# A change to a kernel

A Trainium2 kernel in raw Bass. Each change is traced through the code before it is run; then its result is given, and at the end why.

## The inputs

From the reference program:

~~~python
D_MODEL = 1024
BATCH = 1
SEQ = 256
DEPTH = 2
CHUNK = 64
Q_BLOCK = 128
HEAD_DIM = 64
FOX_HEADS = 8
FOX_DIM = FOX_HEADS * HEAD_DIM
GLA_HEADS = 4
GLA_DK = 64
GLA_DV = 128
GLA_QK = GLA_HEADS * GLA_DK
GLA_V = GLA_HEADS * GLA_DV
GLA_RANK = 16
GLA_TAU = 16.0
MIX_WIDTH = FOX_DIM + GLA_V
IN_COLS = 3 * FOX_DIM + FOX_HEADS + 2 * GLA_QK + 2 * GLA_V + GLA_RANK
S5_GROUP = 16
S5_GROUPS = D_MODEL // S5_GROUP
S5_STATE = 64
D_FF = 2816
N_EXPERTS = 8
TOP_K = 2
EXPERT_FF = 2816
N_EVEN = (DEPTH + 1) // 2
N_ODD = DEPTH // 2
EPS = 1e-6
N_MIXERS = 2
D_PLE = 256
RMS_EPS = 1e-6
SSD_EXPAND = 2
SSD_D_INNER = SSD_EXPAND * D_MODEL
SSD_HEAD_DIM = 64
SSD_HEADS = SSD_D_INNER // SSD_HEAD_DIM
SSD_GROUPS = 8
SSD_D_STATE = 128
SSD_CONV = 5
SSD_CHUNK = 128
SSD_BC = SSD_GROUPS * SSD_D_STATE
SSD_CONV_DIM = SSD_D_INNER + 4 * SSD_BC
SSD_IN_DIM = SSD_D_INNER + SSD_CONV_DIM + 2 * SSD_HEADS
GRID_W = 64
NA_HEAD_DIM = 64
NA_HEADS = D_MODEL // NA_HEAD_DIM
NA_WIN_ROWS = 8
def setup_inputs(seed=0):
    out = dict(first_inputs(seed))
    for name, value in second_inputs(seed + 1).items():
        if name != "x":
            out[name + "_2"] = value
    return out
def setup_inputs(seed=0):
    import zlib
    import numpy as np
    out = dict(_drawn_inputs(seed))
    spreads = {}
    factors = {'e_gla_b2': 8.0,
     'e_gla_norm': 3.807,
     'o_norm_mix': 6.099,
     'o_mod_mix_b': 3.305,
     'o_lam_re': 64.0,
     'o_log_dt': 2.887,
     'o_b_re': 3.283,
     'o_c_re': 2.778,
     'o_c_im': 3.23,
     'ffn1_norm_2': 4.876,
     'mix_norm_2': 2.843,
     'ffn2_norm_2': 7.508,
     'ple_norm_2': 58.613,
     'ple_post_norm_2': 44.857,
     'ssd_d_2': 64.0,
     'ssd_norm_2': 3.977,
     'na_q_norm_2': 28.363,
     'na_k_norm_2': 28.62,
     'na_rpb_2': 64.0,
     'ssd_conv_b_2': 5.815}
    for name, (base, spread) in spreads.items():
        noise = np.random.default_rng([zlib.crc32(name.encode()), seed]).standard_normal(out[name].shape)
        drawn = base * np.exp(spread * noise) if base else spread * noise
        out[name] = __import__('jax').numpy.asarray(drawn.astype(out[name].dtype))
    for name, factor in factors.items():
        out[name] = (out[name] * factor).astype(out[name].dtype)
    return out
~~~

## The kernel

This version passes the check below. Parts that the changes do not touch are left out, as marked.

~~~python
import math
from contextlib import ExitStack
# ... lines 3 to 8 stand in the diff
ACT = mybir.ActivationFunctionType
P = 128
D = 1024
T = 256
FF = 2816
KD = D // P
KF = FF // P
COLS = 256
SETS = 3
GU_UNITS = FF // COLS
DN_UNITS = D // COLS
# ... lines 20 to 22 left out
STAGE_UNITS = dict(
# ... lines 24 to 27 left out
class Unit:
    def __init__(self, c, v=0):
        self.c, self.v, self.r = c, v, c % SETS
    def at(self, d):
        return self.v * SETS + (self.c + d)
    def full(self):
        return self.v * 16 + 16 * (self.c // SETS + 1)
class Tally:
    def __init__(self, sem):
        self.sem, self.n, self.v = sem, 0, 0
    def up(self, ins):
        ins.then_inc(self.sem, 1)
        self.n += 1
    def wait(self, eng):
        eng.wait_ge(self.sem, self.v + self.n)
def program(nc, A, out, stages=ORDER, dump=None):
    base, n_units = {}, 0
    for name in stages:
        base[name] = n_units
        n_units += STAGE_UNITS[name]
# ... lines 48 to 68 stand in the diff
    counts = sb("counts", [1, E_EXP], I32)
    qn_col = sb("qn_col", [P, 1])
    row_max = sb("row_max", [P, 2, 2])
# ... lines 72 to 78 stand in the diff
    halves = sb("halves", [P, P])
    causal = sb("causal", [P, 3, P])
    upper = sb("upper", [P, 3, P])
    lower = sb("lower", [P, 3, P])
    vrows = sb("vrows", [P, 5, P])
    vc = sb("vc", [P, 5, P])
    mods = sb("mods", [P, 4, 24])
    gains = sb("gains", [P, 4, KD])
    c_raw_cols = sb("c_raw_cols", [P, KD])
    csil = sb("csil", [P, KD])
    small = sb("small", [P, 128])
    banks = [ctx.enter_context(nc.psum_tensor(f"bank{i}", [P, 512], F32)) for i in range(8)]
    bank_sum, bank_x = banks[7], banks[6]
    slot_full = [sem(f"slot_full{i}") for i in range(2 * SETS)]
    unit_done = sem("unit_done")
    evac = sem("evac")
    silu_ready = sem("silu_ready")
    sq_ready, sum_ready, std_ready, h_ready = (sem(s) for s in ("sq_ready", "sum_ready", "std_ready", "h_ready"))
    x_ready = sem("x_ready")
    scaled = sem("scaled")
    const_ready = sem("const_ready")
    vec_in = sem("vec_in")
    x_in, c_in = sem("x_in"), sem("c_in")
    x_tr = sem("x_tr")
    vec_tr = sem("vec_tr")
    vec_ready = sem("vec_ready")
    csil_ready = sem("csil_ready")
    mod_ready = sem("mod_ready")
    mod_dve = sem("mod_dve")
    mod_pool = sem("mod_pool")
    out_tr, out_cp, out_done = sem("out_tr"), sem("out_cp"), sem("out_done")
    cols_in = sem("cols_in")
    (prm_in, s5_dt, s5_expo, s5_mag, s5_red, s5_sin, s5_rows, s5_tr, s5_cols, range_ready, sin_ready, tab_ready, raw_in,
     b_zero, b_exp, c_exp, bc_tr, bc_cp) = (sem(n) for n in (
        "prm_in", "s5_dt", "s5_expo", "s5_mag", "s5_red", "s5_sin", "s5_rows", "s5_tr", "s5_cols", "range_ready",
        "sin_ready", "tab_ready", "raw_in", "b_zero", "b_exp", "c_exp", "bc_tr", "bc_cp"))
    bu_ready, bu_turned, turned, scanned, back_c, w_ready, w_used, y_ready, y_read, y_gelu, glu_sig = (
        sem(n) for n in ("bu_ready", "bu_turned", "turned", "scanned", "back_c", "w_ready", "w_used", "y_ready", "y_read",
                         "y_gelu", "glu_sig"))
    (logit_ready, tok_tr, tok_cp, gap_ready, gap_exp, mask_ready, pos_ready, routed, pick_ready, pick_tr, pick_cp, gathered,
     gather_cp, scattered, scatter_read) = (sem(n) for n in (
        "logit_ready", "tok_tr", "tok_cp", "gap_ready", "gap_exp", "mask_ready", "pos_ready", "routed", "pick_ready",
        "pick_tr", "pick_cp", "gathered", "gather_cp", "scattered", "scatter_read"))
    (dt_x, dt_soft, dt_ready, a_exp, dt_tr, dt_cols, pads, conv_in, conv_done, xs_ready, xs_tr, xdt_ready, cb_ready, cb_masked,
     rows_ready, rows_read, seg_ready, decay_exp, weights_f, weights_b, pair_ready, pair_read, y_gated, y_sq, y_sum, y_std,
     y_normed) = (sem(n) for n in (
# ... lines 125 to 127 left out
    rpb_in, qk_raw, qk_sq, qk_sum, qk_std, qk_ready = (
        sem(n) for n in ("rpb_in", "qk_raw", "qk_sq", "qk_sum", "qk_std", "qk_ready"))
    down_freed = sem("down_freed")
    p_in, p_tr, p_cp, post_sq, post_sum, post_std = (sem(n) for n in ("p_in", "p_tr", "p_cp", "post_sq", "post_sum", "post_std"))
    gate_x = sem("gate_x")
    gate_w = sem("gate_w")
    decay_ps, decay_x, soft_ready = sem("decay_ps"), sem("decay_x"), sem("soft_ready")
    cum_ready = sem("cum_ready")
    key_raw, key_exp, key_ready, key_used = sem("key_raw"), sem("key_exp"), sem("key_ready"), sem("key_used")
    query_raw, query_exp, query_ready = sem("query_raw"), sem("query_exp"), sem("query_ready")
    gla_scores, gla_masked, gla_out, gla_sq, gla_sum, gla_std, gla_done = (
# ... lines 139 to 144 stand in the diff
        for i in idx:
            a = a[i]
        return a.rearrange("(k p) m -> p k m", p=P)
    ROWS = [
# ... lines 149 to 154 left out
    for t, rows in enumerate(ROWS):
# ... lines 156 to 165 left out
        for half in range(2):
            vec_loads.append((vrows[row:row + 1, 1, 64 * half:64 * half + 64], A[name]))
    taps = A["ssd_conv_w_2"][0].rearrange("t (j q) -> (t j) q", q=P)
    for half in range(2):
# ... lines 170 to 176 left out
    NORMS = {}
# ... lines 178 to 188 left out
    H_BEFORE = {name: n - (name != "final" and "final" in NORMS and n > NORMS["final"][0])
                for name, (n, _, _) in NORMS.items()}
    def x_whole():
        at, now, nx = {}, (x_ready, 1), 1
        before = dict(even_in="em", even_ffn="ef", s5_in="om", moe="of", final="final", ffn1_0="ffn1_0", ssd_in="mix_0",
                      ffn2_0="ffn2_0", ple_0="ple_0", ffn1_1="ffn1_1", na_in="mix_1", ffn2_1="ffn2_1", ple_1="ple_1")
        for s in stages:
            if s in before:
                at[before[s]] = now
            if s == "moe":
                now = (scatter_read, 1 + 4 * E_EXP)
            if s in ("even_out", "even_ffn", "s5_out", "ffn1_0", "ssd_out", "ffn2_0", "ffn1_1", "na_out", "ffn2_1"):
                now = (evac, base[s] + STAGE_UNITS[s])
            if s in ("final", "ple_0", "ple_1"):
                nx += 1
                now = (x_ready, nx)
# ... lines 205 to 212 stand in the diff
            loops = count // SETS
            with eng.Fori(0, loops) as it:
                for c in range(SETS):
                    body(Unit(first + c, it + outer), it * SETS + c)
            done = loops * SETS
        for c in range(done, count):
            body(Unit(first + c, outer), c)
    def area(first, n, width=T):
        return arena[:, first * T:(first + n) * T].rearrange("p (k t) -> p k t", t=width)
    has = lambda name: name in stages
    EPS_COL, FB_COL, DTB_COL, ALOG_COL = 0, 1, 2, 3
    COL_LOADS = [(small[0:8, FB_COL:FB_COL + 1], A["e_fox_fb"].rearrange("a n -> n a"))]
    COL_LOADS += [(small[32 * d:32 * d + 32, c:c + 1], A[n][0, d:d + 1, :].rearrange("a n -> n a"))
# ... lines 226 to 253 left out
    NS = 32
# ... lines 255 to 280 left out
    ssd_seg = [[flat2(area(48, 6)), flat2(area(54, 6))], [flat2(hT[:, 0:6, :]), flat2(act[:, 16:22, :])]]
    ssd_cb = [[t[:, 3 * P * d:3 * P * (d + 1)] for d in range(2)] for t in (std, rs)]
    ssd_x = [[flat2(sq[:, 4 * b + 2 * d:4 * b + 2 * d + 2, :]).rearrange("p (s f) -> p s f", s=2) for d in range(2)] for b in range(2)]
# ... lines 284 to 287 left out
    d_rows = sb("d_rows", [16, P + 2])
    conv_buf = silu_g[:, :, :].rearrange("p r t -> p (r t)")[:, 0:4 * 260].rearrange("p (j t) -> p j t", t=260)
    na_q, na_k, na_v = area(0, 8), area(8, 8), area(16, 8, D)
    na_bias = flat2(area(24, 24)).rearrange("p (h r c) -> p h r c", h=16, c=64)
# ... lines 292 to 297 stand in the diff
    ffn_mod_parts = lambda i: sq[:, 2 * i:2 * i + 2, :]
    EF_AT = {1: 0, 2: 1, 3: 2, 6: 3, 7: 4, 8: 5}
    ef_bank = lambda i: (bank_x, bank_sum)[i % 2]
    def mod_weights(name):
        return A[name][0].rearrange("(p k) m -> p k m", p=P)
    def mod_in_ffn(eng, first, gate_up, modulation, down, early=lambda *a: None):
        def both(layer, u, i, *mod):
            early(*mod)
            layer(u, i)
            modulation(*mod)
        gate_up(Unit(first), 0)
        with eng.Fori(0, 2) as it:
            for c in range(3):
                both(gate_up, Unit(first + 1 + 2 * c, it * 2), it * 3 + (c + 1), Unit(first + 2 + 2 * c, it * 2), 0, it * 3 + c, c)
        n = first + 13
        for c in range(3):
            both(gate_up, Unit(n + 2 * c), 7 + c, Unit(n + 1 + 2 * c), 1, c, c)
        n += 6
        gate_up(Unit(n), 10)
        for i in range(3):
            both(down, Unit(n + 1 + 2 * i), i, Unit(n + 2 + 2 * i), 1, 3 + i, i)
        down(Unit(n + 7), 3)
# ... lines 320 to 326 left out
    with nc.Block() as block:
        @block.sync
        def _(sp):
            sp.dma_start(c_raw_cols[:, :], A["c"].rearrange("a (p k) -> p (a k)", p=P)).then_inc(c_in, 16)
            sp.dma_start(sq[:, :, :].rearrange("p k t -> p (k t)").rearrange("p (a d) -> p a d", a=2),
                         A["x"][0].rearrange("(a p) d -> p a d", p=P)).then_inc(x_in, 16)
            def load(u, s, src):
                kk, m = src.shape[1], src.shape[2]
                sp.dma_start(slot(u, s, kk)[:, :, 0:m], src).then_inc(slot_full[2 * u.r + s], 16)
            for dst, src in COL_LOADS:
                sp.dma_start(dst, src).then_inc(cols_in, 16)
            sp.dma_start(gla_w2[:, :], A["e_gla_w2"][0]).then_inc(cols_in, 16)
            sp.dma_start(d_rows[:, P:P + 2], A["ssd_d_2"].rearrange("a (j g) -> j (a g)", g=2)).then_inc(cols_in, 16)
            sp.dma_start(router[:, :, :], w3("o_router", 0)).then_inc(cols_in, 16)
            if has("s5_prep"):
                for n, name in enumerate(("o_lam_re", "o_lam_im")):
                    sp.dma_start(prm(n), A[name][0].rearrange("(i g) q -> i (g q)", g=2)).then_inc(prm_in, 16)
                sp.dma_start(prm(2, 2), A["o_log_dt"].rearrange("a (i g) -> i (a g)", g=2)).then_inc(prm_in, 16)
            def freed(u):
                if u.c >= SETS or not isinstance(u.v, int):
                    sp.wait_ge(unit_done, u.at(1 - SETS))
            def columns(stage, w, count=None, first=0, col0=0):
                def body(u, i):
                    freed(u)
                    for s in range(2):
                        load(u, s, w[:, :, bass.ds(i * (2 * COLS) + (col0 + s * COLS), COLS)])
                repeat(sp, base[stage] + first, count or STAGE_UNITS[stage], body)
            def rows_halved_unit(u, w, i):
                half = w.shape[1] // 2
# ... lines 356 to 361 left out
            def even_ffn():
                def gate_up(u, i):
                    freed(u)
                    for s, name in enumerate(("e_ffn_gate", "e_ffn_up")):
                        load(u, s, w3(name, 0)[:, :, bass.ds(i * COLS, COLS)])
                def modulation(u, which, i, place):
                    freed(u)
                    for s in range(2):
                        load(u, s, mod_weights(("o_mod_mix_w", "o_mod_ffn_w")[which])[:, :, bass.ds(i * (2 * COLS) + s * COLS, COLS)])
                mod_in_ffn(sp, base["even_ffn"], gate_up, modulation,
                           lambda u, i: rows_halved_unit(u, w3("e_ffn_down", 0), i))
            def ffn(stage, w_gate, w_up, w_down):
                def body(u, i):
                    freed(u)
                    for s, w in enumerate((w_gate, w_up)):
                        load(u, s, w[:, :, bass.ds(i * COLS, COLS)])
                repeat(sp, base[stage], GU_UNITS, body)
                rows_halved(base[stage] + GU_UNITS, w_down, DN_UNITS)
            def ffn2(stage, name, i):
                gu = w3(f"{name}_w_gu_2", i)
                ffn(stage, gu[:, :, 0:FF], gu[:, :, FF:2 * FF], w3(f"{name}_w_down_2", i))
            MODW = dict(mod_em="e_mod_mix_w", mod_ef="e_mod_ffn_w")
            for stage in stages:
# ... lines 385 to 399 left out
                if stage == "moe":
                    first = base[stage]
                    kinds = [A[n][0].rearrange("e (k p) m -> e p k m", p=P) for n in ("o_exp_gate", "o_exp_up", "o_exp_down")]
                    with sp.Fori(0, E_EXP) as e:
                        def expert_columns(n, col, rows=slice(0, KF)):
                            return kinds[n][bass.ds(e, 1), :, rows, col].rearrange("a p k m -> p (a k) m")
                        def body(u, i):
                            freed(u)
                            for s in range(2):
                                load(u, s, expert_columns(s, bass.ds(i * COLS, COLS), slice(0, KD)))
                        repeat(sp, first, GU_UNITS, body, outer=e * 5)
                        for i in range(DN_UNITS):
                            u = Unit(first + GU_UNITS + i, e * 5)
                            freed(u)
                            sp.sem_inc(down_freed, 1)
                            for s in range(2):
                                load(u, s, expert_columns(2, slice(i * COLS, (i + 1) * COLS), slice(11 * s, 11 * s + 11)))
# ... lines 417 to 422 left out
                    columns(stage, w, 16, first=1)
                if stage == "ssd_out":
                    rows_halved(base[stage], w3("ssd_w_out_2", 0), 4)
                if stage == "na_in":
# ... lines 427 to 440 stand in the diff
                    columns(stage, w3("ple_w_gate_2", int(stage[4])), 2)
                    columns(stage, w3("ple_w_proj_2", int(stage[4])), 2, first=2)
            sp.wait_ge(cols_in, 16 * (len(COL_LOADS) + 3))
            if has("moe"):
                sp.wait_ge(down_freed, E_EXP * DN_UNITS)
            sp.wait_ge(out_cp, 4)
            sp.dma_start(out[0].rearrange("(a p) d -> p a d", p=P),
                         sq[:, :, :].rearrange("p k t -> p (k t)").rearrange("p (a d) -> p a d", a=2)).then_inc(out_done, 16)
            sp.wait_ge(out_done, 16)
# ... lines 450 to 574 left out
        def _(pe):
            mm = nc.tensor.matmul
# ... lines 577 to 592 left out
            def banks_free(u):
                if u.c >= SETS or not isinstance(u.v, int):
                    pe.wait_ge(evac, u.at(1 - SETS))
            def wide(u, kk, rhs, ready=None, n=T):
                banks_free(u)
                for s in range(2):
                    pe.wait_ge(slot_full[2 * u.r + s], u.full())
                    w = slot(u, s, kk)
                    for t in range(2):
                        for k in range(kk):
                            if ready and s == t == 0:
                                ready(k)
                            i = mm(banks[2 * u.r + s][:, t * n:(t + 1) * n], w[:, k, t * P:(t + 1) * P], rhs(k),
                                   start=(k == 0), stop=(k == kk - 1))
                i.then_inc(unit_done, 1)
            def tokens_first(u, kk, lhs, width=COLS):
                banks_free(u)
                for s in range(2):
                    pe.wait_ge(slot_full[2 * u.r + s], u.full())
# ... lines 612 to 615 left out
                i.then_inc(unit_done, 1)
            def deep(u, kk, rhs, ready=None):
                banks_free(u)
                for s in range(2):
                    pe.wait_ge(slot_full[2 * u.r + s], u.full())
                for t in range(2):
                    for k in range(kk):
                        s, j = divmod(k, kk // 2)
                        if ready and t == 0:
                            ready(k)
                        i = mm(banks[2 * u.r][:, t * T:(t + 1) * T], slot(u, s, kk // 2)[:, j, t * P:(t + 1) * P], rhs(k),
                               start=(k == 0), stop=(k == kk - 1))
                i.then_inc(unit_done, 1)
            def norm(name):
                n = NORMS[name][0]
                pe.wait_ge(sq_ready, n + 1)
                for k in range(KD):
                    i = mm(bank_sum[:, 0:T], ones[:, 0:P], sq[:, k, :], start=(k == 0), stop=(k == KD - 1))
                i.then_inc(sum_ready, 1)
            def h_of(name):
                n = H_BEFORE[name]
                return lambda k: pe.wait_ge(h_ready, KD * n + k + 1)
            def h(k):
                return hT[:, k, :]
            def mod_sums(u, parts, bank):
# ... lines 641 to 644 left out
                i.then_inc(unit_done, 1)
# ... lines 646 to 651 left out
            def mod_ef(i):
                u = Unit(base["mod_ef"] + i)
                pe.wait_ge(mod_pool, 2 * (i + 1))
                pe.wait_ge(evac, base["mod_ef"] + max(i - 1, 0))
                mod_sums(u, ef_parts(i), ef_bank(i))
            def even_ffn():
                norm("ef")
                first = base["even_ffn"]
                ready = h_of("ef")
                def modulation(u, which, i, place):
                    banks_free(u)
                    pe.wait_ge(mod_dve, (i + (6 * which + 7)) * MOD_STEPS)
                    mod_sums(u, ffn_mod_parts(place), banks[2 * u.r])
                def hidden(k):
                    pe.wait_ge(evac, first + max(k // 2 * 2, 1))
                mod_in_ffn(pe, first, lambda u, i: wide(u, KD, h, ready if u.c == first else None), modulation,
# ... lines 668 to 684 stand in the diff
                    if h >= 2:
                        pe.wait_ge(score_max, g - 1)
                    bank = banks[h % 2]
                    for a in range(2):
                        w = at.widths[a]
                        i = mm(bank[:, at.span(a)], at.q[at.part(h), h // 2, a * P:(a + 1) * P], at.k[at.part(h), h // 2, 0:w],
                               start=True, stop=False)
                        i = mm(bank[:, at.span(a)], *at.bias(h, a), start=False, stop=True)
# ... lines 693 to 726 left out
            def even_mixer():
                norm("em")
                first = base["even_in"]
                ready = h_of("em")
                u = Unit(first)
                banks_free(u)
                for s, n in ((0, 8), (1, 16)):
                    pe.wait_ge(slot_full[2 * u.r + s], u.full())
# ... lines 735 to 738 left out
                i.then_inc(unit_done, 1)
# ... lines 740 to 742 left out
                pe.wait_ge(evac, first + 1)
# ... lines 744 to 820 left out
            def moe():
                norm("of")
                ready = h_of("of")
# ... lines 824 to 833 left out
                for b in range(4):
                    a, half = divmod(b, 2)
# ... lines 836 to 848 left out
                def expert(e, n):
# ... lines 850 to 867 left out
                    def gate_up(u, i):
                        pe.wait_ge(gather_cp, e * 4 + 4)
                        wide(u, KD, lambda k: xg[:, k, 0:n], n=n)
# ... lines 871 to 894 left out
            def ssd():
                norm("mix_0")
                first = base["ssd_in"]
                ready = h_of("mix_0")
# ... lines 899 to 918 left out
                def pair(g, n):
# ... lines 920 to 995 left out
            def ple(stage):
                i = int(stage[4])
                norm(stage)
                ready = h_of(stage)
# ... lines 1000 to 1014 left out
            for stage in stages:
# ... lines 1016 to 1029 left out
                if stage == "s5_out":
                    out_product(stage, lambda k: pe.wait_ge(evac, base["s5_glu"] + k // 4 + 1))
# ... lines 1032 to 1053 left out
            for b in range(4):
                a, half = divmod(b, 2)
                for j in range(4):
                    k = 4 * half + j
# ... lines 1058 to 1060 left out
        def _(se):
            activation = nc.scalar.activation
            tally = Tally(a_chain)
            for dst, src in vec_loads:
# ... lines 1065 to 1088 stand in the diff
                    se.wait_ge(evac, u.at(1 - SETS))
                activation(silu_g[:, u.r, :], banks[2 * u.r][:, :], ACT.Silu).then_inc(silu_ready, 1)
            def store(stage, i, dst, func=ACT.Copy, scale=1.0):
                u = Unit(base[stage] + i)
                se.wait_ge(unit_done, u.at(1))
                for s in range(2):
                    ins = activation(dst(s), banks[2 * u.r + s][:, :], func, scale=scale)
                ins.then_inc(evac, 1)
            def flat(t):
                return t.rearrange("p k t -> p (k t)")
            def by_half(v, s):
                return v[:, :, s * COLS:(s + 1) * COLS]
            def store_tokens(stage, i, v, col0=0):
                u = Unit(base[stage] + i)
                se.wait_ge(unit_done, u.at(1))
# ... lines 1104 to 1106 left out
                ins.then_inc(evac, 1)
# ... lines 1108 to 1113 left out
            def attention(at):
# ... lines 1115 to 1121 left out
                def copy(h):
# ... lines 1123 to 1127 left out
                    activation(probsT[:, h % 2, 0:n], banks[2 + h % 2][:, 0:n], ACT.Copy).then_inc(prob_cp, 1)
                def read(j):
                    se.wait_ge(head_out, at.first + 2 * j + 2)
                    activation(at.out(j), banks[4 + j % 2][:, 0:T], ACT.Copy).then_inc(heads_read, 1)
# ... lines 1132 to 1138 left out
            def even_mixer():
# ... lines 1140 to 1143 left out
                se.wait_ge(unit_done, u.at(1))
                activation(gate_in[0:8, 2, :], banks[2 * u.r][0:8, 0:T], ACT.Identity, bias=small[0:8, FB_COL:FB_COL + 1])\
                    .then_inc(gate_x, 1)
                activation(soft[0:16, 2, :], banks[2 * u.r + 1][0:16, 0:T], ACT.Copy).then_inc(evac, 1)
# ... lines 1148 to 1225 left out
            def moe():
                norm("of")
                first = base["moe"]
                for b in range(4):
                    a, half = divmod(b, 2)
                    se.wait_ge(tok_tr, b + 1)
                    activation(h_tok[:, a, half * 512:half * 512 + 512], banks[b][:, :], ACT.Copy).then_inc(tok_cp, 1)
# ... lines 1233 to 1235 left out
                def expert(e, n):
                    se.wait_ge(pick_tr, e + 1)
                    activation(pick_t[:, 0:n // P, :], bank_x[:, 0:2 * n].rearrange("p (s t) -> p s t", t=T), ACT.Copy).then_inc(pick_cp, 1)
                    for j in range(4):
                        se.wait_ge(gathered, e * 4 + (j + 1))
                        activation(xg[:, 2 * j:2 * j + 2, 0:n],
                                   (bank_sum, bank_x)[j % 2][:, 0:2 * n].rearrange("p (k t) -> p k t", k=2), ACT.Copy).then_inc(gather_cp, 1)
                    def body(u, i):
                        se.wait_ge(unit_done, u.at(1))
                        se.wait_ge(evac, u.at(1 - SETS))
                        activation(silu_g[:, u.r, 0:2 * n], banks[2 * u.r][:, 0:2 * n], ACT.Silu).then_inc(silu_ready, 1)
                    repeat(se, first, GU_UNITS, body, outer=e * 5)
                    for i in range(DN_UNITS):
                        u = Unit(first + GU_UNITS + i, e * 5)
                        se.wait_ge(unit_done, u.at(1))
                        activation(yg[:, 0:n // P, i * COLS:(i + 1) * COLS],
                                   banks[2 * u.r][:, 0:2 * n].rearrange("p (s m) -> p s m", m=COLS), ACT.Copy).then_inc(evac, 1)
                by_count(se, expert)
            def ssd():
# ... lines 1255 to 1262 left out
                se.wait_ge(unit_done, u.at(1))
                activation(dt_rows[0:64, 0, :], banks[2 * u.r][0:64, 0:T], ACT.Identity, bias=small[0:64, DTB_COL:DTB_COL + 1]).then_inc(evac, 1)
                se.wait_ge(evac, first + 1)
# ... lines 1266 to 1273 left out
                for i in range(13):
                    if i < 12:
                        u = Unit(first + 5 + i)
                        se.wait_ge(unit_done, u.at(1))
# ... lines 1278 to 1282 left out
                        ins.then_inc(evac, 1)
                    if i >= 1:
                        se.wait_ge(conv_done, i)
                        t = arena[:, 4 * (i - 1) * T:4 * i * T]
# ... lines 1287 to 1291 left out
                for half in range(2):
                    se.wait_ge(y_gated, 4 * half + 4)
                    if half == 0:
                        se.wait_ge(pair_ready, 16)
# ... lines 1296 to 1303 stand in the diff
                    if n >= 1:
                        se.wait_ge(qk_ready, n)
                    for j in range(2):
                        ins = activation(std[:, j * 2 * T:(j + 1) * 2 * T], banks[6 + j][:, :], ACT.Sqrt, bias=small[:, 0:1], scale=1.0 / 64)
                    ins.then_inc(qk_std, 1)
                for c in range(4):
                    u = Unit(first + c)
                    dst = (na_q, na_k)[c // 2]
                    se.wait_ge(unit_done, u.at(1))
                    if c >= 2:
                        se.wait_ge(qk_sum, c - 1)
                    for s in range(2):
                        activation(flat(sq[:, 4 * (c % 2) + 2 * s:4 * (c % 2) + 2 * s + 2, :]), banks[2 * u.r + s][:, :], ACT.Square)\
                            .then_inc(qk_raw, 1)
                    nc.scalar.activation(flat(dst[:, 4 * (c % 2):4 * (c % 2) + 2, :]), banks[2 * u.r][:, :], ACT.Copy).then_inc(qk_sq, 1)
                    activation(flat(dst[:, 4 * (c % 2) + 2:4 * (c % 2) + 4, :]), banks[2 * u.r + 1][:, :], ACT.Copy).then_inc(evac, 1)
# ... lines 1320 to 1325 left out
            def ple(stage):
                i = int(stage[4])
                se.wait_ge(evac, base[stage])
                nc.scalar.dma_start(p_tok, A["p_2"][i, 0].rearrange("(a p) m -> p a m", p=P)).then_inc(p_in, 16)
# ... lines 1330 to 1333 left out
                activation(flat(pT), bank_x[:, :], ACT.Copy).then_inc(p_cp, 1)
                for c in range(2):
                    store(stage, 2 + c, lambda s: flat(act[:, 8 + 4 * c + 2 * s:8 + 4 * c + 2 * s + 2, :]))
                se.wait_ge(evac, base[stage] + 4)
                activation(sq[:, :, :], act[:, 8:16, :], ACT.Square).then_inc(post_sq, 1)
                se.wait_ge(post_sum, i + 1)
                activation(std[:, 0:T], bank_sum[:, 0:T], ACT.Sqrt, bias=small[:, 0:1], scale=1.0 / D).then_inc(post_std, 1)
            for stage in stages:
# ... lines 1342 to 1351 left out
                if stage == "moe":
                    moe()
                if stage == "ssd_in":
                    ssd()
# ... lines 1356 to 1362 stand in the diff
                    norm("final")
                if stage[:4] == "ple_":
                    ple(stage)
        @block.vector
        def _(ve):
# ... lines 1368 to 1379 left out
            def norm(name):
                n, gain, shift = NORMS[name]
                ve.wait_ge(std_ready, n + 1)
                tally.up(nc.vector.reciprocal(rs[:, 0:T], std[:, 0:T]))
                tally.wait(ve)
                for k in range(KD):
                    ins = nc.vector.scalar_tensor_tensor(
                        out=(xT if name == "final" else hT)[:, k, :], in0=xT[:, k, :], scalar=gain(k), in1=rs[:, 0:T],
                        op0=ALU.mult, op1=ALU.mult)
                    if name != "final":
                        ins.then_inc(scaled if shift else h_ready, 1)
                if name == "final":
                    ins.then_inc(x_ready, 1)
            def mod_products(u, parts, before):
                for s in range(2):
                    ve.wait_ge(slot_full[2 * u.r + s], u.full())
                for k in range(KD):
                    for s in range(2):
# ... lines 1398 to 1400 left out
                        else:
                            ve.wait_ge(mod_dve, before + (2 * (k - 1) + s + 1))
# ... lines 1403 to 1405 left out
            def mod_out(u, m, i, bank):
                ve.wait_ge(unit_done, u.at(1))
                col = i * 4
                dst, bias = ((mods[:, m, col:col + 4], vc[:, 2, 24 * m + col:24 * m + col + 4]) if isinstance(i, int) else
                             (mods[:, m, bass.ds(col, 4)], vc[:, 2, bass.ds(col + 24 * m, 4)]))
                nc.vector.tensor_tensor(dst, bank[:, 0:4], bias, ALU.add).then_inc(evac, 1)
            def mod_gain(m, last):
                name = ("e_norm_mix", "e_norm_ffn", "o_norm_mix", "o_norm_ffn")[m]
                ve.wait_ge(evac, last + 1)
# ... lines 1415 to 1425 left out
            def even_ffn():
                norm("ef")
                first = base["even_ffn"]
                def gate_up(u, i):
                    ve.wait_ge(silu_ready, i + (silus[0] + 1))
                    gate_times_up(u, i)
                def products(u, which, i, place):
                    ve.wait_ge(unit_done, u.at(1 - 2 * SETS))
                    mod_products(u, ffn_mod_parts(place), (i + (6 * which + 6)) * MOD_STEPS)
                def modulation(u, which, i, place):
                    mod_out(u, 2 + which, i, banks[2 * u.r])
                def down(u, i):
                    ve.wait_ge(unit_done, u.at(1))
                    add_to_x(u, i, lambda k: mods[:, 1, 16 + k:17 + k])
                mod_in_ffn(ve, first, gate_up, modulation, down, early=products)
                silus[0] += GU_UNITS
                mod_gain(2, base["even_ffn"] + STAGE_UNITS["even_ffn"] - 1)
                mod_gain(3, base["even_ffn"] + STAGE_UNITS["even_ffn"] - 1)
            def add_to_x(u, i, gate):
                x = xT[:, 2 * i:2 * i + 2, :].rearrange("p k t -> p (k t)")
                if not callable(gate):
                    nc.vector.scalar_tensor_tensor(out=x, in0=banks[u.r * 2][:, :], scalar=gate, in1=x,
                                                   op0=ALU.mult, op1=ALU.add).then_inc(evac, 1)
                    return
                for t in range(2):
                    xt = xT[:, 2 * i + t, :]
                    ins = nc.vector.scalar_tensor_tensor(out=xt, in0=banks[u.r * 2][:, t * T:(t + 1) * T],
                                                         scalar=gate(2 * i + t), in1=xt, op0=ALU.mult, op1=ALU.add)
                ins.then_inc(evac, 1)
# ... lines 1455 to 1470 stand in the diff
            def like(t, mask):
                return t.rearrange("p (b c) -> p b c", c=64) if len(mask.shape) == 3 else t
            def attention(at):
# ... lines 1474 to 1563 left out
            def s5_prep():
# ... lines 1565 to 1573 left out
                pair = lambda t: t.rearrange("p (g q) -> p g q", g=2)
                step = dt.rearrange("p (g q) -> p g q", q=1).to_broadcast([NS, 2, 64])
# ... lines 1576 to 1586 left out
                sn, half, cs = prm(8), prm(9), prm(11)
# ... lines 1588 to 1671 left out
            def moe():
# ... lines 1673 to 1723 left out
                def expert(e, n):
                    def body(u, i):
                        ve.wait_ge(silu_ready, e * GU_UNITS + (i + (silus[0] + 1)))
                        vec.tensor_tensor(act[:, bass.ds(i * 2, 2), 0:n], silu_g[:, u.r, 0:2 * n].rearrange("p (k t) -> p k t", k=2),
                                          banks[2 * u.r + 1][:, 0:2 * n].rearrange("p (k t) -> p k t", k=2), ALU.mult).then_inc(evac, 1)
# ... lines 1729 to 1739 left out
            def ssd():
# ... lines 1741 to 1750 left out
                step = std[0:64, 2 * T:3 * T]
# ... lines 1752 to 1760 left out
                for i in range(12):
                    ve.wait_ge(evac, first + 6 + i)
                    for tap in range(5):
                        if tap:
                            tally.wait(ve)
                        for t in range(4):
                            j = 4 * i + t
                            out, src = arena[:, j * T:(j + 1) * T], conv_buf[:, t, tap:tap + T]
# ... lines 1769 to 1911 left out
            for b in range(4):
                a, half = divmod(b, 2)
# ... lines 1914 to 1930 left out
~~~

## The check

Each version is built for the chip and then run in the instruction-level simulator with its race detector on. The run must end, and the outputs must be finite and agree with the reference within bounds. A version can fail by a data race, a semaphore race, a deadlock, NaN or inf, wrong values, a read of memory that it has not written, or a refusal by the build. The simulator fills memory that was never written with NaN and refuses most reads of bytes that still belong to an earlier tile. The race detector takes semaphore waits and drains, with what follows from them, as order. Queue order serves between TensorE's matmuls and transposes, except in the row-tile case below; on another engine it does not order a compute instruction's write after an earlier compute instruction's read, whatever the distance. It also counts as data races, when nothing orders them, two engines on one PSUM bank and 32-partition quadrant, reads included; two matmuls from different row tiles of one tiling mode into one bank and quadrant; and two Pool instructions in which different Q7 cores both read or both write the same 16 partitions, the cores being counted from each operand's start partition. A wait on an engine's compute instruction covers its earlier compute instructions. Most reads of SBUF or PSUM bytes last written under another tensor's name are refused, padding included.

## Change 1, to the kernel above

~~~diff
--- before.py
+++ after.py
@@ -3,6 +3,7 @@
 import concourse.bass as bass
 from concourse import mybir
 F32 = mybir.dt.float32
+F32R = mybir.dt.float32r
 I32 = mybir.dt.int32
 U32 = mybir.dt.uint32
 ALU = mybir.AluOpType
@@ -48,21 +49,26 @@
     ctx = ExitStack()
     def sb(name, shape, dt=F32):
         return ctx.enter_context(nc.sbuf_tensor(name, shape, dt))
+    def sb_both(name, shape):
+        with nc.sbuf_tensor(name + "_r", shape, F32R) as rounded:
+            pass
+        return sb(name, shape), rounded
     def sem(name):
         return ctx.enter_context(nc.semaphore(name))
-    ring = sb("ring", [P, 2 * SETS, 11 * COLS])
+    ring, ring_r = sb_both("ring", [P, 2 * SETS, 11 * COLS])
     xT = sb("xT", [P, KD, T])
-    hT = sb("hT", [P, KD, T])
-    sq = sb("sq", [P, KD, T])
-    act = sb("act", [P, KF, T])
-    arena = sb("arena", [P, 64 * T])
+    hT, hT_r = sb_both("hT", [P, KD, T])
+    sq, sq_r = sb_both("sq", [P, KD, T])
+    act, act_r = sb_both("act", [P, KF, T])
+    store_area, store_area_r = sb_both("store_area", [P, 72 * T])
+    arena = store_area[:, 0:64 * T]
+    ptmp, rs = store_area[:, 64 * T:68 * T], store_area[:, 68 * T:72 * T]
     silu_g = sb("silu_g", [P, SETS, 2 * T])
     gla_w2 = sb("gla_w2", [16, T])
     ramp = sb("ramp", [P, T])
     window = sb("window", [P, 64])
     parity = sb("parity", [P, 10])
     s5c = sb("s5c", [P, 4, 32])
-    ptmp = sb("ptmp", [P, 4 * T])
     router = sb("router", [P, KD, E_EXP])
     route = sb("route", [P, 16, 10])
     route_u = sb("route_u", [P, 2, E_EXP], U32)
@@ -72,7 +78,6 @@
     row_sum = sb("row_sum", [P, 2, 2])
     row_inv = sb("row_inv", [P, 2, 2])
     std = sb("std", [P, 4 * T])
-    rs = sb("rs", [P, 4 * T])
     ident = sb("ident", [P, P])
     ones = sb("ones", [P, T])
     mirror = sb("mirror", [P, P])
@@ -139,6 +144,8 @@
         sem(n) for n in ("gla_scores", "gla_masked", "gla_out", "gla_sq", "gla_sum", "gla_std", "gla_done"))
     score_ready, score_max, prob_exp, prob_ready, prob_tr, prob_cp, head_out, heads_read = (
         sem(n) for n in ("score_ready", "score_max", "prob_exp", "prob_ready", "prob_tr", "prob_cp", "head_out", "heads_read"))
+    w_high, w_low, h_high, h_low, act_high, act_low = (
+        sem(n) for n in ("w_high", "w_low", "h_high", "h_low", "act_high", "act_low"))
     v_chain, a_chain, p_chain = sem("v_chain"), sem("a_chain"), sem("p_chain")
     def w3(name, *idx):
         a = A[name]
@@ -205,8 +212,8 @@
         at["end"] = now
         return at
     X_AT = x_whole()
-    def slot(u, s, kk):
-        return ring[:, 2 * u.r + s, 0:kk * COLS].rearrange("p (k m) -> p k m", m=COLS)
+    def slot(u, s, kk, rounded=False):
+        return (ring_r if rounded else ring)[:, 2 * u.r + s, 0:kk * COLS].rearrange("p (k m) -> p k m", m=COLS)
     def repeat(eng, first, count, body, outer=0):
         done = 0
         if count >= 2 * SETS and first >= SETS:
@@ -292,6 +299,20 @@
     NA = Attention(n_fox, 16, na_q, na_k, na_v, lambda j: act[:, j, :], (T, T),
                    lambda h, a: window[:, :].rearrange("p (b c) -> p b c", b=1).to_broadcast([P, 4, 64]),
                    lambda h, a: (mirror[:, :], na_bias[:, h, 2 - 2 * a:6 - 2 * a, :].rearrange("p r c -> p (r c)")))
+    SPLIT = [s for s in stages if s[:5] in ("ffn1_", "ffn2_")]
+    h_hi, h_hi_r, h_lo_r = sq, sq_r, hT_r
+    act_hi, act_hi_r = (t[:, 48 * T:(48 + KF) * T].rearrange("p (k t) -> p k t", t=T) for t in (store_area, store_area_r))
+    def high_area(first, n, rounded):
+        return (store_area_r if rounded else store_area)[:, first * T:(first + n) * T].rearrange("p (k t) -> p k t", t=T)
+    def gate_up_high(stage, u, s, rounded=True):
+        last = (base[stage] + GU_UNITS - 1) % SETS
+        return high_area(16 * ((u.r - last - 1) % SETS) + KD * s, KD, rounded)
+    def down_high(i, s, rounded=True):
+        return high_area(24 * (i % 2) + 11 * s, 11, rounded)
+    def slots_before(stage, i):
+        return (i + SPLIT.index(stage) * STAGE_UNITS[stage]) * 2
+    def next_unit(u):
+        return Unit(u.c + 1, u.v)
     MOD_STEPS = 2 * KD
     em_parts = lambda i: area(2 * i, 2)
     ef_parts = lambda i: sq[:, 2 * (i % 4):2 * (i % 4) + 2, :]
@@ -427,14 +448,6 @@
                     columns(stage, w3("na_w_qkv_2", 0))
                 if stage == "na_out":
                     columns(stage, w3("na_w_out_2", 0))
-                if stage == "ffn1_1" or (stage == "na_in" and not has("ffn1_1")):
-                    if has("ffn2_0"):
-                        sp.wait_ge(evac, base["ffn2_0"])
-                    for half, low in ((0, -2), (1, -3)):
-                        for i in range(6):
-                            src = bass.AP(tensor=A["na_rpb_2"].tensor, offset=(low + i + 7) * 31 + 15 - 63,
-                                          ap=[[1, 64], [15 * 31, 16], [1, 64]])
-                            sp.dma_start(na_bias[64 * half:64 * half + 64, :, i, :], src).then_inc(rpb_in, 16)
                 if stage[:5] in ("ffn1_", "ffn2_"):
                     ffn2(stage, stage[:4], int(stage[5]))
                 if stage[:4] == "ple_":
@@ -668,17 +681,54 @@
                            lambda u, i: deep(u, KF, lambda k: act[:, k, :], hidden if i == 0 else None))
             def ffn(stage, name):
                 norm(name)
-                ready = h_of(name)
-                first = base[stage]
-                wide(Unit(first), KD, h, ready)
-                repeat(pe, first + 1, GU_UNITS - 1, lambda u, i: wide(u, KD, h))
-                gu = first + GU_UNITS
-                def hidden(k):
-                    pe.wait_ge(evac, first + k // 2 + 1)
+                first, n = base[stage], SPLIT.index(stage)
+                def three_passes(out, terms, blocks, ready=None):
+                    for p, (w, x) in enumerate(terms):
+                        for k in range(blocks):
+                            if ready:
+                                ready(p, k)
+                            i = mm(out, w(k), x(k), start=(p == k == 0), stop=(p == 2 and k == blocks - 1))
+                    return i
+                def h_parts(p, k):
+                    if p == 0:
+                        pe.wait_ge(h_high, KD * n + k + 1)
+                    if p == 2:
+                        pe.wait_ge(h_low, KD * n + k + 1)
+                def gate_up(u, i):
+                    banks_free(u)
+                    for s in range(2):
+                        pe.wait_ge(w_low, slots_before(stage, i) + (s + 1))
+                        high, low = gate_up_high(stage, u, s), slot(u, s, KD, rounded=True)
+                        for t in range(2):
+                            cols = slice(t * P, (t + 1) * P)
+                            w_hi, w_lo = lambda k: high[:, k, cols], lambda k: low[:, k, cols]
+                            x_hi, x_lo = lambda k: h_hi_r[:, k, :], lambda k: h_lo_r[:, k, :]
+                            i_ = three_passes(banks[2 * u.r + s][:, t * T:(t + 1) * T],
+                                              ((w_hi, x_hi), (w_lo, x_hi), (w_hi, x_lo)), KD,
+                                              h_parts if u.c == first and s == t == 0 else None)
+                    i_.then_inc(unit_done, 1)
+                def act_parts(p, k):
+                    if p == 0:
+                        pe.wait_ge(act_high, GU_UNITS * n + k // 2 + 1)
+                    if p == 2:
+                        pe.wait_ge(act_low, GU_UNITS * n + k // 2 + 1)
+                def down(i):
+                    u = Unit(first + GU_UNITS + i)
+                    banks_free(u)
+                    pe.wait_ge(w_low, slots_before(stage, GU_UNITS + i) + 2)
+                    for t in range(2):
+                        cols = slice(t * P, (t + 1) * P)
+                        w_hi = lambda k: down_high(i, k // 11)[:, k % 11, cols]
+                        w_lo = lambda k: slot(u, k // 11, 11, rounded=True)[:, k % 11, cols]
+                        x_hi, x_lo = lambda k: act_hi_r[:, k, :], lambda k: act_r[:, k, :]
+                        i_ = three_passes(banks[2 * u.r][:, t * T:(t + 1) * T],
+                                          ((w_hi, x_hi), (w_lo, x_hi), (w_hi, x_lo)), KF,
+                                          act_parts if i == t == 0 else None)
+                    i_.then_inc(unit_done, 1)
+                gate_up(Unit(first), 0)
+                repeat(pe, first + 1, GU_UNITS - 1, lambda u, i: gate_up(u, i + 1))
                 for i in range(DN_UNITS):
-                    deep(Unit(gu + i), KF, lambda k: act[:, k, :], hidden if i == 0 else None)
-            def tok(v):
-                return v
+                    down(i)
             def attention(at, banks_ready):
                 def scores(h):
                     g = at.first + h
@@ -1065,24 +1115,57 @@
                 nc.scalar.dma_start(dst, src).then_inc(vec_in, 16)
             se.wait_ge(c_in, 16)
             activation(csil[:, :], c_raw_cols[:, :], ACT.Silu).then_inc(csil_ready, 1)
-            def norm(name):
+            def norm(name, meanwhile=None):
                 n, _, shift = NORMS[name]
                 se.wait_ge(*X_AT[name])
                 activation(sq[:, :, :], xT[:, :, :], ACT.Square).then_inc(sq_ready, 1)
+                if meanwhile:
+                    meanwhile()
                 se.wait_ge(sum_ready, n + 1)
                 activation(std[:, 0:T], bank_sum[:, 0:T], ACT.Sqrt, bias=small[:, 0:1], scale=1.0 / D).then_inc(std_ready, 1)
                 if shift:
                     for k in range(KD):
                         se.wait_ge(scaled, KD * n + k + 1)
                         activation(hT[:, k, :], hT[:, k, :], ACT.Identity, bias=shift(k)).then_inc(h_ready, 1)
+            def even_ffn():
+                norm("ef")
+                mod_in_ffn(se, base["even_ffn"], lambda u, i: silu(u), lambda *a: None, lambda u, i: None)
+            def high_part(u, s, kk, dst):
+                se.wait_ge(slot_full[2 * u.r + s], u.full())
+                activation(dst, slot(u, s, kk), ACT.Copy).then_inc(w_high, 1)
             def ffn(stage, name):
-                norm(name)
                 first = base[stage]
-                if stage == "even_ffn":
-                    mod_in_ffn(se, first, lambda u, i: silu(u), lambda *a: None, lambda u, i: None)
-                else:
-                    silu(Unit(first))
-                    repeat(se, first + 1, GU_UNITS - 1, lambda u, i: silu(u))
+                def gate_up(u):
+                    for s in range(2):
+                        high_part(u, s, KD, gate_up_high(stage, u, s))
+                def down(i):
+                    u = Unit(first + GU_UNITS + i)
+                    se.wait_ge(unit_done, u.at(-1))
+                    for s in range(2):
+                        high_part(u, s, 11, down_high(i, s))
+                def hidden(u, i):
+                    se.wait_ge(evac, u.at(1))
+                    pair = act[:, 2 * i:2 * i + 2, :] if isinstance(i, int) else act[:, bass.ds(i * 2, 2), :]
+                    high = act_hi_r[:, 2 * i:2 * i + 2, :] if isinstance(i, int) else act_hi_r[:, bass.ds(i * 2, 2), :]
+                    activation(high, pair, ACT.Copy).then_inc(act_high, 1)
+                def step(u, i):
+                    if u.c == first + GU_UNITS - 1:
+                        down(0)
+                    else:
+                        se.wait_ge(unit_done, u.at(2 - SETS))
+                        gate_up(next_unit(u))
+                    silu(u)
+                    if u.c > first:
+                        hidden(Unit(u.c - 1, u.v), i - 1)
+                norm(name, meanwhile=lambda: gate_up(Unit(first)))
+                for k in range(KD):
+                    se.wait_ge(h_ready, KD * H_BEFORE[name] + k + 1)
+                    activation(h_hi_r[:, k, :], hT[:, k, :], ACT.Copy).then_inc(h_high, 1)
+                step(Unit(first), 0)
+                repeat(se, first + 1, GU_UNITS - 1, lambda u, i: step(u, i + 1))
+                hidden(Unit(first + GU_UNITS - 1), GU_UNITS - 1)
+                for i in range(1, DN_UNITS):
+                    down(i)
             def silu(u):
                 se.wait_ge(unit_done, u.at(1))
                 if u.c >= SETS or not isinstance(u.v, int):
@@ -1296,8 +1379,14 @@
                     activation(flat((sq, hT)[half][:, :, :]), arena[:, 8 * half * T:8 * (half + 1) * T], ACT.Square).then_inc(y_sq, 1)
                 se.wait_ge(y_sum, 1)
                 activation(std[:, 0:T], bank_sum[:, 0:T], ACT.Sqrt, bias=small[:, 0:1], scale=1.0 / 2048).then_inc(y_std, 1)
+            def load_biases():
+                for half, low in ((0, -2), (1, -3)):
+                    for i in range(6):
+                        src = bass.AP(tensor=A["na_rpb_2"].tensor, offset=(low + i + 7) * 31 + 15 - 63,
+                                      ap=[[1, 64], [15 * 31, 16], [1, 64]])
+                        nc.scalar.dma_start(na_bias[64 * half:64 * half + 64, :, i, :], src).then_inc(rpb_in, 16)
             def na():
-                norm("mix_1")
+                norm("mix_1", meanwhile=load_biases)
                 first = base["na_in"]
                 def roots(n):
                     se.wait_ge(qk_sum, n + 1)
@@ -1356,7 +1445,7 @@
                 if stage == "na_in":
                     na()
                 if stage == "even_ffn":
-                    ffn(stage, "ef")
+                    even_ffn()
                 if stage[:5] in ("ffn1_", "ffn2_"):
                     ffn(stage, stage)
                 if stage == "final":
@@ -1455,16 +1544,44 @@
             def gate_times_up(u, i):
                 nc.vector.tensor_tensor(act[:, bass.ds(i * 2, 2), :].rearrange("p k t -> p (k t)"), silu_g[:, u.r, :],
                                         banks[2 * u.r + 1][:, :], ALU.mult).then_inc(evac, 1)
+            def low_part(u, s, kk, high, before):
+                ve.wait_ge(w_high, before + (s + 1))
+                nc.vector.tensor_tensor(slot(u, s, kk, rounded=True), slot(u, s, kk), high, ALU.subtract).then_inc(w_low, 1)
             def ffn(stage, name, gate):
-                norm(name)
-                first = base[stage]
-                def body(u, i):
+                first, n = base[stage], SPLIT.index(stage)
+                def gate_up(u, i):
+                    for s in range(2):
+                        low_part(u, s, KD, gate_up_high(stage, u, s, rounded=False), slots_before(stage, i))
+                def down(i):
+                    for s in range(2):
+                        low_part(Unit(first + GU_UNITS + i), s, 11, down_high(i, s, rounded=False), slots_before(stage, GU_UNITS + i))
+                def hidden(i):
+                    ve.wait_ge(act_high, i + (GU_UNITS * n + 1))
+                    pair = act[:, 2 * i:2 * i + 2, :] if isinstance(i, int) else act[:, bass.ds(i * 2, 2), :]
+                    high = act_hi[:, 2 * i:2 * i + 2, :] if isinstance(i, int) else act_hi[:, bass.ds(i * 2, 2), :]
+                    low = act_r[:, 2 * i:2 * i + 2, :] if isinstance(i, int) else act_r[:, bass.ds(i * 2, 2), :]
+                    nc.vector.tensor_tensor(low, pair, high, ALU.subtract).then_inc(act_low, 1)
+                def step(u, i):
+                    if u.c == first + GU_UNITS - 1:
+                        down(0)
+                    else:
+                        gate_up(next_unit(u), i + 1)
                     ve.wait_ge(silu_ready, i + (silus[0] + 1))
                     gate_times_up(u, i)
-                body(Unit(first), 0)
-                repeat(ve, first + 1, GU_UNITS - 1, lambda u, i: body(u, i + 1))
+                    if u.c > first:
+                        hidden(i - 1)
+                gate_up(Unit(first), 0)
+                norm(name)
+                for k in range(KD):
+                    ve.wait_ge(h_high, KD * n + k + 1)
+                    nc.vector.tensor_tensor(h_lo_r[:, k, :], hT[:, k, :], h_hi[:, k, :], ALU.subtract).then_inc(h_low, 1)
+                step(Unit(first), 0)
+                repeat(ve, first + 1, GU_UNITS - 1, lambda u, i: step(u, i + 1))
                 silus[0] += GU_UNITS
+                hidden(GU_UNITS - 1)
                 for i in range(DN_UNITS):
+                    if i + 1 < DN_UNITS:
+                        down(i + 1)
                     u = Unit(first + GU_UNITS + i)
                     ve.wait_ge(unit_done, u.at(1))
                     add_to_x(u, i, gate)
~~~

### Trace

1. Hunks in diff order.
 - `F32R` is added.
 - `sb_both` opens an F32R tensor, closes it, then opens an F32 tensor of the same shape. It serves `ring`, `hT`, `sq`, `act` and `store_area`. `arena`, `ptmp` and `rs` become views of `store_area` (72·T columns).
 - Six semaphores are added: `w_high`, `w_low`, `h_high`, `h_low`, `act_high`, `act_low`. `slot` gains `rounded`.
 - Index helpers: `gate_up_high`, `down_high`, `slots_before`, `next_unit`.
 - SP loses the `na_rpb_2` loads.
 - PE `ffn` becomes three F32R passes, and `tok` goes.
 - ACT gains the high parts, `meanwhile`, its own `even_ffn`, and `load_biases`.
 - DVE gains the low parts.

2. Space. Before: `arena` 64·T, `ptmp` 4·T and `rs` 4·T; after: one 72·T tensor. Each `_r` tensor is released before its twin is allocated, so the total does not grow. The intent is that twins share an address; the allocator's code is not printed, and the design only makes sense that way.

3. Do the high regions collide? With `last = first+10`, unit `first` gives (−11)%3 = 1, so 16·T to 32·T. The next takes 32 to 48, the next 0 to 16. The last three units take 0, 16 and 32. `down_high(0)` covers 0 to 22 and overlaps units last−2 and last−1. `down(0)` waits `unit_done` at `u.at(-1)`, which means units through last−1 are finished. `down(1)` covers 24 to 46 and waits for `last`. `down(2)` and `down(3)` wait for down units 0 and 1. In `step`, `u.at(2 - SETS)` means through u−2, the previous holder of the region of u+1. The waits fit exactly.

4. Does `act_hi` (48·T to 70·T) hurt `rs` at 68·T? The norm uses `rs[:, 0:T]`. Blocks 20 and 21 are written only by `hidden` for i = 10, after `evac` of the last gate unit, so DVE's norm is long over. Pool uses of `ptmp` are in omitted lines and cannot be judged.

5. Loop arithmetic. `repeat(se, first + 1, 10, ...)` runs three loop trips of three, then one static unit with c = 9, namely `first+10`. There `u.c == first + GU_UNITS - 1` holds and `down(0)` is taken. In the loop u.c is first+1 to first+3, so the test is false and `next_unit` gives c+1 with the same v. `slots_before(stage, i)` is 2·(i + 15n): unit 0 waits 1 and 2, unit 5 waits 11 and 12, unit 10 waits 21 and 22, and down unit 3 ends at 30. ACT raises `w_high` in the same order, so all three engines agree.

6. Deadlock? ACT at step u does high(u+1), silu(u), hidden(u−1). DVE does low(u+1), product(u), low hidden(u−1). PE unit u needs low(u), produced one step earlier. ACT's hidden(u−1) needs `evac` of u−1, which DVE raised in step u−1. At the first trip ACT does the high part of `first` before `sum_ready`, and PE's norm matmuls need only `sq_ready`. On DVE `gate_up(Unit(first))` precedes the norm and needs `w_high` from that same `meanwhile`. At the end ACT's `hidden(10)` needs `evac` of the last product, and DVE's `hidden(10)` needs that `act_high`; then `down(1)` follows on both. No cycle appears.

7. Races on in-place rewrites. ACT reads the slot and raises `w_high`; DVE rewrites the slot after that wait; PE reads after `w_low`, which also carries the ACT write. SP reloads after `unit_done`. For `hT`, `h_ready` then `h_high` then `h_low` form the same chain, and ACT overwrites `sq` only after `sum_ready`, when PE has finished its sums. For `act`, ACT waits `evac`, DVE waits `act_high`, PE waits both semaphores per block pair. Each pair of accesses is ordered.

8. Moved bias loads. `na_bias` is 24·T to 48·T, which `ffn1_1` now uses. `load_biases` is issued on ACT's queue after `se.wait_ge(*X_AT[name])`, the `evac` of all of `ffn1_1`, which DVE raised after PE's last product. Twelve DMAs still raise `rpb_in`, as the SP block did. The first high write of each FFN stage likewise follows its X wait.

9. PSUM and operand rules. ACT reads bank 2r, DVE reads 2r and 2r+1 after `silu_ready`, as before; `banks_free` stays. Accumulation starts at p = k = 0 and stops at p = 2 with the last block. The two column halves share a bank, but the first group ends before the second starts, so clearing bits over the bank (the Trainium skill, "PSUM — Partial Sum Buffer") spoils no open group. F32R operands reach PE only from instructions that output F32R: ACT copies and DVE subtractions. Builder rules for F32R beyond this are not shown. `tok` could still be named in omitted PE lines; that is not judged.

10. Names: under which tensor is each byte written and read?
 - Low weights: written `ring_r`, read by PE as `ring_r`. Consistent.
 - Low hidden and low h: written `act_r` and `hT_r`, read by PE under those names. Consistent.
 - High weights: ACT runs `high_part(u, s, KD, gate_up_high(stage, u, s))` with the default `rounded=True`, so the writer's name is `store_area_r`. PE also reads `store_area_r`. DVE, however, calls `gate_up_high(stage, u, s, rounded=False)`, whose view is `store_area`.

11. Is that DVE read after the write, with no write under the plain name between? `ve.wait_ge(w_high, before + (s + 1))` makes DVE read exactly the bytes ACT just wrote, for the first FFN unit at 16·T to 24·T. Nothing writes them as `store_area` between the two. The check states that most reads of bytes last written under another tensor's name are refused. `store_area` and `store_area_r` are two tensors from two `nc.sbuf_tensor` calls, the latter already released. The same mismatch recurs: ACT writes `h_hi_r` (`sq_r`) and DVE reads `h_hi` (`sq`); ACT writes `act_hi_r` and DVE reads `act_hi`.

12. Could some path avoid it? `low_part` runs in every `ffn1_` or `ffn2_` stage on every schedule, and its wait forces the ACT write first. The first meeting is `gate_up(Unit(first))` of the first `ffn1_` or `ffn2_` stage, before that stage's norm.

13. Weighing. Indices, waits, order and regions close. The cross-name read in step 11 is certain on every schedule and stops the run when met; no race or wrong value was found ahead of it. The remaining doubt is whether the refusal truly applies to a deliberately overlaid pair, since the design is uniform and careful elsewhere. Taken as stated, the forecast is a refused read in the simulator at the first low-part subtraction.

Verdict before the run: it reads memory that it has not written, or goes out of bounds (chance of passing: 32 in 100).

### Result

The version read memory that it had not written, or went out of bounds.

~~~text
RuntimeError: Attempt to read data for sbuf tensor store_area (id: 16) accessed memory that's potentially conflicting with
  - store_area_r (line 53, 
~~~

## Trying a fix

Steps 10 and 11 found this fault. The message names store_area (id: 16) as the tensor read and store_area_r, from line 53, as the conflicting one. The list is cut after "(line 53,". The same slip stands at the down weights, h_hi and act_hi, so all four DVE reads need the _r view.

~~~diff
--- before.py
+++ after.py
@@ -1552,12 +1552,12 @@
                 def gate_up(u, i):
                     for s in range(2):
-                        low_part(u, s, KD, gate_up_high(stage, u, s, rounded=False), slots_before(stage, i))
+                        low_part(u, s, KD, gate_up_high(stage, u, s), slots_before(stage, i))
                 def down(i):
                     for s in range(2):
-                        low_part(Unit(first + GU_UNITS + i), s, 11, down_high(i, s, rounded=False), slots_before(stage, GU_UNITS + i))
+                        low_part(Unit(first + GU_UNITS + i), s, 11, down_high(i, s), slots_before(stage, GU_UNITS + i))
                 def hidden(i):
                     ve.wait_ge(act_high, i + (GU_UNITS * n + 1))
                     pair = act[:, 2 * i:2 * i + 2, :] if isinstance(i, int) else act[:, bass.ds(i * 2, 2), :]
-                    high = act_hi[:, 2 * i:2 * i + 2, :] if isinstance(i, int) else act_hi[:, bass.ds(i * 2, 2), :]
+                    high = act_hi_r[:, 2 * i:2 * i + 2, :] if isinstance(i, int) else act_hi_r[:, bass.ds(i * 2, 2), :]
                     low = act_r[:, 2 * i:2 * i + 2, :] if isinstance(i, int) else act_r[:, bass.ds(i * 2, 2), :]
                     nc.vector.tensor_tensor(low, pair, high, ALU.subtract).then_inc(act_low, 1)
@@ -1575,5 +1575,5 @@
                 for k in range(KD):
                     ve.wait_ge(h_high, KD * n + k + 1)
-                    nc.vector.tensor_tensor(h_lo_r[:, k, :], hT[:, k, :], h_hi[:, k, :], ALU.subtract).then_inc(h_low, 1)
+                    nc.vector.tensor_tensor(h_lo_r[:, k, :], hT[:, k, :], h_hi_r[:, k, :], ALU.subtract).then_inc(h_low, 1)
                 step(Unit(first), 0)
                 repeat(ve, first + 1, GU_UNITS - 1, lambda u, i: step(u, i + 1))
~~~

Each high part is now written by ACT and read by DVE and PE under one name, while the full values keep the plain name of their writer. Addresses, counts and space do not change. The new risk is a DVE subtraction with one F32 and one F32R input, which the build might refuse. A read in a left-out line of bytes last written under an _r name could also show now. Neither is likely enough to outweigh a pass. Chance of passing: 69 in 100.

The patched version passed the check.

The pass confirms that DVE may read the high parts under ACT's names, and that a subtraction of one F32 and one F32R input builds and stays within the bounds. It was not run on a chip. The patch only quiets the check: bytes, waits and arithmetic stay. It gives up no overlap and no part of the change. The plain views `h_hi` and `act_hi` and the `rounded` switches of `gate_up_high` and `down_high` are left without a use in the printed lines. No run tested the four edits one by one.

## Why change 1 failed

The deciding rule is the check's own: "Most reads of SBUF or PSUM bytes last written under another tensor's name are refused, padding included". Before the change `arena`, `ptmp`, `rs`, `hT`, `sq` and `act` each had one name, and no rounded twin lay over them.

By the code only the checker objects: `w_high` is raised by the ACT copy itself and orders the write before the read, and the names select the same overlaid bytes. Not run on a chip.

The trace in hindsight. The forecast was right. Steps 10 and 11 decided it, by setting ACT's default view beside DVE's `rounded=False` view; step 12 found the likely first meeting.

Step 9 is false in "DVE reads 2r and 2r+1 after `silu_ready`". After that wait `gate_times_up` reads only `banks[2 * u.r + 1]`; bank 2r is read in `add_to_x`, after `ve.wait_ge(unit_done, u.at(1))`.

The result settles step 13's doubt whether the refusal applies to a deliberate overlay, and supports step 2's guess of a shared address. Step 4 on `ptmp` and step 9 on `tok` rested on left-out lines; the patch leaves both as change 1 made them, and the patched version passed.

To carry over. When a change lays two tensors over the same bytes, check for each read that the last writer used the same tensor name; ordering by semaphore does not satisfy this checker, while a read through the writer's own tensor did here.
